# A change to a kernel

A Trainium2 kernel in raw Bass. Each change is traced through the code before it is run; then its result is given, and at the end why.

## The inputs

From the reference program:

~~~python
D_MODEL = 1024
BATCH = 1
SEQ = 512
DEPTH = 1
MEM_LEN = 256
HEAD_DIM = 64
CONV_CH = D_MODEL // 4
ATTN_HEADS = (3 * D_MODEL // 4) // HEAD_DIM
ATTN_WIDTH = ATTN_HEADS * HEAD_DIM
MIX_WIDTH = CONV_CH + ATTN_WIDTH
IN_WIDTH = 2 * CONV_CH + 3 * ATTN_WIDTH
CONV_KERNEL = 31
DILATED_BRANCHES = ((128, 1), (512, 4), (2048, 16))
ROPE_THETA = 10000.0
MEM_HEADS = 4
MEM_HEAD_DIM = D_MODEL // MEM_HEADS
N_GROUPS = 4
EXPERTS_PER_GROUP = 8
N_EXPERTS = N_GROUPS * EXPERTS_PER_GROUP
TOP_K = 2
EXPERT_FF = D_MODEL // 2
DISPATCH_BLOCK = 256
NORM_EPS = 1e-6
LN_EPS = 1e-5
N_HEADS_ATTN = 8
D_ATTN = N_HEADS_ATTN * HEAD_DIM
Q_BLOCK = 128
D_SSM = D_MODEL // 2
SSM_GROUP = 16
N_SSM_GROUPS = D_SSM // SSM_GROUP
SSM_STATE = 64
DT_MIN = 1e-3
DT_MAX = 1e-1
N_EXPERT_GROUPS = 4
N_EXPERTS_2 = N_EXPERT_GROUPS * EXPERTS_PER_GROUP
D_EXPERT = D_MODEL // 4
D_IN_PROJ = 3 * D_ATTN + N_HEADS_ATTN + D_SSM + 2 * D_MODEL
EPS = 1e-6
NEG_INF = -1e30
_drawn_inputs = setup_inputs
def setup_inputs(seed=0):
    out = dict(first_inputs(seed))
    for name, value in second_inputs(seed + 1).items():
        if name != "x":
            out[name + "_2"] = value
    return out
def setup_inputs(seed=0):
    import zlib
    import numpy as np
    out = dict(_drawn_inputs(seed))
    spreads = {}
    factors = {'xattn_norm_g': 4.065,
     'mem_norm_g': 3.891,
     'b_router': 5.224,
     'norm_mix_g_2': 3.472,
     'q_norm_g_2': 8.0,
     'k_norm_g_2': 6.496,
     'ssm_A_re_2': 64.0,
     'ssm_B_re_2': 3.155,
     'ssm_B_im_2': 3.254,
     'b_router_group_2': 28.421,
     'b_router_expert_2': 17.942,
     'b_group': 3.398,
     'norm_ffn_g_2': 5.241}
    for name, (base, spread) in spreads.items():
        noise = np.random.default_rng([zlib.crc32(name.encode()), seed]).standard_normal(out[name].shape)
        drawn = base * np.exp(spread * noise) if base else spread * noise
        out[name] = __import__('jax').numpy.asarray(drawn.astype(out[name].dtype))
    for name, factor in factors.items():
        out[name] = (out[name] * factor).astype(out[name].dtype)
    return out
~~~

## The kernel

This version passes the check below. Parts that the changes do not touch are left out, as marked.

~~~python
import math
from contextlib import ExitStack
import numpy as np
import concourse.bass as bass
from concourse import mybir
P = 128
F32 = mybir.dt.float32
I32 = mybir.dt.int32
ACT = mybir.ActivationFunctionType
ALU = mybir.AluOpType
AX = mybir.AxisListType.X
D = 1024
SEQ = 512
T = SEQ // P
# ... lines 15 to 23 left out
NE = 32
# ... lines 25 to 33 left out
SS = 16
# ... lines 35 to 38 left out
RING = 4
EXPERT_RING = 6
WORK = 12288
# ... lines 42 to 76 left out
def shared_semaphores():
# ... lines 78 to 127 left out
    for what, family, first, n in (("lt", "sp_exp", 3, T), ("lsum", "k_done", 4, T), ("rowtok", "sp_ang", 1, 1),
# ... lines 129 to 146 left out
def recycled_semaphores():
# ... lines 148 to 152 left out
    earlier = ("raw_ready", "rot_c_ready", "swap_used", "rotated", "conv_tap", "conv_turned", "conv_done",
               "ctok_in", "ln_done", "ln_sig", "angles", "ln_var", "ln_rstd", "sines", "swapped_0", "zeros", "zeroed",
               "halves_set", "a1_norm_act", "id_in", "mem_in", "sp_ra", "sp_sin", "x5_max", "x5_norm",
               "g_ready", "gt_turned", "gt_out", "ks_ready", "sp_done", "tab_sin", "g_late")
# ... lines 157 to 160 left out
def build(nc, a, out):
    es = ExitStack()
    with es:
# ... lines 164 to 166 left out
        def S(name):
            name = RECYCLED.get(name, name)
            name = SHARED.get(name, (name, 0))[0]
            if name not in sems:
                sems[name] = es.enter_context(nc.semaphore(name))
            return sems[name]
        def since(name):
            return SHARED.get(name, (name, 0))[1]
        ps = es.enter_context(nc.psum_tensor("ps", [P, 8, 512], F32))
        ring = sb("ring", [P, EXPERT_RING, KD * 512])
        spare = ring[:, RING:EXPERT_RING, :].rearrange("p a n -> p (a n)")
# ... lines 178 to 181 left out
        work = sb("work", [P, WORK])
# ... lines 183 to 186 left out
        junk2 = spare[:, 0:D]
# ... lines 188 to 193 left out
        class Area:
            def __init__(self, start=0):
                self.at = start
            def take(self, *shape):
                n = int(np.prod(shape))
                v = work[:, self.at:self.at + n]
# ... lines 200 to 208 left out
        def end_stage(name, eng):
            stage_n[name] += 1
            eng.drain().then_inc(S("stage_done"), 1)
            eng.wait_ge(S("stage_done"), 3 * stage_n[name])
        def pass_stage(name, eng):
            stage_n[name] += 1
            eng.drain().then_inc(S("stage_done"), 1)
# ... lines 216 to 276 left out
        def load_part(sp, part):
            for i, (nm, w, c0, c1) in enumerate(chunks):
# ... lines 279 to 294 left out
                elif nm[0] == "h":
                    sp.dma_start(place_of(nm).rearrange("p (a n) -> p a n", n=256),
                                 Hm[:, 8 * hf:8 * hf + 8, :].rearrange("p i (c n) -> p (i c) n", c=2)[:, :, 32:288]
# ... lines 298 to 357 left out
        ctok = spare[:, 1024:2048].rearrange("p (t n) -> p t n", t=T)
        big1 = spare[:, 2048:4156]
        cpad = big1[:, 0:1084].rearrange("p (c n) -> p c n", c=2)
        cacc = big1[:, 1084:2108].rearrange("p (c n) -> p c n", c=2)
        mask1 = spare[:, 6208:6208 + 3 * P + SEQ]
        cos_t, sin_t = xn[:, 0, 0:SEQ], xn[:, 0, SEQ:D]
        raw_swapped = lambda f: work[:, 9216 + 512 * (f % 2):9728 + 512 * (f % 2)]
# ... lines 365 to 368 left out
        big2 = spare[:, 4160:6208].rearrange("p (a n) -> p a n", a=2)
        posi = spare[:, 7168:7680].bitcast(I32)
# ... lines 371 to 496 left out
        def stage1_dve(dve):
# ... lines 498 to 528 left out
            dve.drain().then_inc(S("angles"), 1)
# ... lines 530 to 625 left out
        pr1 = lambda i: (junk2 if i % 4 < 2 else work[:, WORK - D:WORK])[:, (i % 2) * 512:(i % 2) * 512 + 512]
        pT1 = lambda hp: (spare[:, 2048:6144] if hp % 2 else kept[:, 2 * T * D:3 * T * D]).rearrange(
            "p (m c q) -> p m c q", m=2, c=4)
        sq1 = lambda hp: spare[:, 7168 + 512 * (hp % 2):7680 + 512 * (hp % 2)]
        var1, rstd1, sd1 = st[:, 56:60], st[:, 60:64], st[:, 24:28]
        memx = work[:, 9216:11264].rearrange("p (m n) -> p m n", m=MT)
        memT = work[:, 9216:11264].rearrange("p (m k n) -> p m k n", m=MT, k=KD)
        def kv(u):
            at = (6144, 3072)[u // 2 % 2] + 512 * (u // 4) + 256 * (u % 2)
            return work[:, at:at + 256]
# ... lines 636 to 800 left out
                                                    scale=col("mem_g", k))
                    last.then_inc(S("m4_out"), 1)
                if i >= 5 and i % 4 == 1 and (i - 5) // 4 < KV_IN_LOOP - 1:
                    keep_kv(act, (i - 5) // 4, loop_bank)
                if i == N1 + 6:
                    keep_kv(act, KV_IN_LOOP - 1, loop_bank)
                if i >= 15 and (i - 15) % 8 == 0:
                    hp = (i - 15) // 8
                    act.wait_ge(S("a1_pv"), since("a1_pv") + hp + 1)
                    nc.scalar.activation(sq1(hp), ps[:, 6, :], ACT.Square).then_inc(S("a1_sq"), 1)
                    nc.scalar.activation(hT[:, 2 + hp, :], ps[:, 6, :], ACT.Identity, scale=col("attn_out_g", hp)).then_inc(
                        S("a1_out"), 1)
            keep_kv(act, KV_IN_LOOP, ps[:, 3, 0:256])
            nc.scalar.activation(sc[:, 0, :], col("log_dt", 0, SS), ACT.Exp).then_inc(S("sp_exp"), 1)
            end_stage("act", act)
        def attn1_pool(pool):
            for j in range(N1):
                if not by_act(j):
                    pool.wait_ge(S("a1_rden"), since("a1_rden") + j + 1)
                    nc.gpsimd.tensor_scalar(pr1(j), pr1(j), rden[:, j:j + 1], None, ALU.mult).then_inc(S("a1_norm"), 1)
            pool.wait_ge(S("nm_var"), since("nm_var") + 1)
            nc.gpsimd.tensor_tensor(rstd1, var1, halves[:, 0:T], ALU.pow).then_inc(S("nm_rstd"), 1)
        def conv_mix_pe(pe):
            for t in range(T):
                pe.wait_ge(S("nm_xn"), since("nm_xn") + t + 1)
            for k in range(2):
                for t in range(T):
                    last = nc.tensor.transpose(ps[:, 4 + k, t * P:t * P + P], ctok[:, t, k * P:k * P + P], ident[:, :])
                last.then_inc(S("nm_turned"), 1)
        def conv_mix_act(act):
            for k in range(2):
                act.wait_ge(S("nm_turned"), since("nm_turned") + k + 1)
                nc.scalar.activation(hT[:, k, :], ps[:, 4 + k, :], ACT.Identity, scale=col("conv_out_g", k)).then_inc(
                    S("m4_out"), 1)
        A5 = Area(kx_end := 5 * 2048)
        pxT = lambda h: (work[:, 0:1024] if h % 2 else big1[:, 0:1024]).rearrange("p (m q) -> p m q", m=MT)
        qx = lambda f: work[:, 512 * f:512 * f + 512] if f < 2 else work[:, 8192 + 512 * f:8704 + 512 * f]
        def mem_act(act):
            s5_scalars_act(act)
            conv_mix_act(act)
        def s5_tables_act(act):
            act.wait_ge(S("sp_tab"), 1)
            nc.scalar.activation(tab_cs, tab_cs, ACT.Sin).then_inc(S("tab_sin"), 1)
        zeros = work[:, WORK - D:WORK]
        Gm = nc.dram_tensor("ssm_g", [P, SS * PAIR], F32).ap()
        Hm = nc.dram_tensor("ssm_h", [P, SS, 2 * 288], F32).ap()
        Tm = nc.dram_tensor("ssm_t", [4, P, 4, 2, 256], F32).ap()
        Km = nc.dram_tensor("ssm_tabs", [P, 3 * SS * CH], F32).ap()
        small = work[:, 8192:9216]
        raw_bc = work[:, 5120:6144]
        B_bar = raw_bc[:, 0:512].rearrange("p (c i n) -> p c i n", c=2, n=16)
        C_raw = raw_bc[:, 512:1024].rearrange("p (c i n) -> p c i n", c=2, n=16)
        sc = small[:, 0:320].rearrange("p (a b) -> p a b", b=SS)
        pw = small[:, 320:608].rearrange("p (c e b) -> p c e b", c=2, b=SS)
        nim = small[:, 608:752].rearrange("p (e b) -> p e b", b=SS)
        prv = small[:, 752:1008].rearrange("p (c e b) -> p c e b", c=2, b=SS)
        tab_cs = work[:, 0:2 * SS * CH].rearrange("p (a s n) -> p a s n", a=2, n=CH)
        tab_r = junk2[:, :].rearrange("p (s n) -> p s n", n=CH)
        by_quad = lambda v: v.rearrange("p (f q) n -> p q f n", q=4)
        B_mask = spare[:, 7168:8192].rearrange("p (c i h n) -> p c i h n", c=2, i=SS, h=2)
        H_buf = spare[:, 3072:5376].rearrange("p (a f c e h n) -> p a f c e h n", a=2, f=2, c=2, e=9, h=2)
        H_tmp = spare[:, 5376:6528].rearrange("p (a f e n) -> p a f e n", a=4, f=2, e=9)
# ... lines 863 to 869 stand in the diff
        def pair_of(n):
            return n // 4 + 4 * (n % 4)
        def s5_scalars_act(act):
            act.wait_ge(S("sp_ra"), 1)
            nc.scalar.activation(sc[:, 3, :], sc[:, 1, :], ACT.Exp).then_inc(S("sp_exp"), 1)
            nc.scalar.activation(sc[:, 15, :], sc[:, 1, :], ACT.Exp, scale=float(STEPS)).then_inc(S("sp_exp"), 1)
            act.wait_ge(S("sp_ang"), 1)
            nc.scalar.activation(sc[:, 5:7, :], sc[:, 5:7, :], ACT.Sin).then_inc(S("sp_sin"), 1)
        def s5_scalars_dve(dve):
            def L(i):
                link("dve", dve, i)
            v = lambda i: sc[:, i, :]
            ar, ai = col("a_re", 0, SS), col("a_im", 0, SS)
            dve.wait_ge(S("sp_exp"), 1)
            L(dve.tensor_tensor(v(1), ar, v(0), ALU.mult))
            dve.sem_inc(S("sp_ra"), 1)
            L(dve.tensor_tensor(v(2), ai, v(0), ALU.mult))
            sin_cos_dve(dve, v(2), v(4), v(5), v(6), True)
            dve.sem_inc(S("sp_ang"), 1)
            dve.wait_ge(S("sp_exp"), 2)
            dve.wait_ge(S("sp_sin"), 1)
            L(dve.tensor_tensor(pw[:, 0, 1, :], v(3), v(5), ALU.mult))
            L(dve.tensor_tensor(pw[:, 1, 1, :], v(3), v(6), ALU.mult))
            L(dve.memset(pw[:, 0, 0, :], 1.0))
            L(dve.memset(pw[:, 1, 0, :], 0.0))
            L(dve.tensor_scalar(v(9), pw[:, 0, 1, :], -1.0, None, ALU.add))
            L(dve.tensor_tensor(v(11), ar, ar, ALU.mult))
            L(dve.tensor_tensor(v(12), ai, ai, ALU.mult))
            L(dve.tensor_tensor(v(11), v(11), v(12), ALU.add))
            L(dve.reciprocal(v(11), v(11)))
            L(dve.tensor_tensor(v(12), v(9), ar, ALU.mult))
            L(dve.tensor_tensor(v(13), pw[:, 1, 1, :], ai, ALU.mult))
            L(dve.tensor_tensor(v(12), v(12), v(13), ALU.add))
            L(dve.tensor_tensor(v(12), v(12), v(11), ALU.mult))
            L(dve.tensor_tensor(v(13), pw[:, 1, 1, :], ar, ALU.mult))
            L(dve.tensor_tensor(v(14), v(9), ai, ALU.mult))
            L(dve.tensor_tensor(v(13), v(13), v(14), ALU.subtract))
            L(dve.tensor_tensor(v(13), v(13), v(11), ALU.mult))
            for n in (1, 2, 4):
                tmp = junk[:, 0:4 * n * SS].rearrange("p (a e b) -> p a e b", a=4, b=SS)
                lo = [pw[:, c, 1:n + 1, :] for c in range(2)]
                by = [pw[:, c, n:n + 1, :].to_broadcast([P, n, SS]) for c in range(2)]
                L(dve.tensor_tensor(tmp[:, 0], lo[0], by[0], ALU.mult))
                L(dve.tensor_tensor(tmp[:, 1], lo[1], by[1], ALU.mult))
                L(dve.tensor_tensor(tmp[:, 2], lo[0], by[1], ALU.mult))
                L(dve.tensor_tensor(tmp[:, 3], lo[1], by[0], ALU.mult))
                L(dve.tensor_tensor(pw[:, 0, n + 1:2 * n + 1, :], tmp[:, 0], tmp[:, 1], ALU.subtract))
                L(dve.tensor_tensor(pw[:, 1, n + 1:2 * n + 1, :], tmp[:, 2], tmp[:, 3], ALU.add))
            L(dve.tensor_scalar(nim[:, :, :], pw[:, 1], -1.0, None, ALU.mult))
            for s in range(STEPS):
                L(dve.tensor_copy(prv[:, :, (s % 2) * 4 + s // 2, :], pw[:, :, STEPS - 1 - s, :]))
            dve.sem_inc(S("sp_done"), 1)
            L(dve.tensor_scalar(v(7), v(2), float(STEPS), None, ALU.mult))
            L(dve.tensor_scalar(v(4), v(7), 1.0 / TWO_PI, ROUND, ALU.mult, ALU.add))
            L(dve.tensor_scalar(v(4), v(4), -ROUND, None, ALU.add))
            for c in split_two_pi():
                L(dve.scalar_tensor_tensor(v(7), v(4), -c, v(7), ALU.mult, ALU.add))
            L(dve.tensor_scalar(v(8), v(7), 3072.0, None, ALU.add))
            L(dve.tensor_scalar(v(8), v(8), -3072.0, None, ALU.add))
            L(dve.tensor_tensor(v(16), v(7), v(8), ALU.subtract))
            full = [P, SS, CH]
            chunk = row("iota_chunk").unsqueeze(1).to_broadcast(full)
            fl = lambda w: w.rearrange("p a b -> p (a b)")
            ts = tab_cs[:, 1]
            turn = work[:, 2048:3072].rearrange("p (s n) -> p s n", n=CH)
# ... lines 935 to 939 left out
        def s5_tables_dve(dve, piece):
# ... lines 941 to 947 left out
            turn = work[:, 2048:3072].rearrange("p (s n) -> p s n", n=CH)
# ... lines 949 to 957 left out
                L(dve.tensor_scalar(fl(ts), fl(ts), -math.pi, math.pi, ALU.max, ALU.min))
                dve.sem_inc(S("sp_tab"), 1)
            else:
                dve.wait_ge(S("sp_exp"), 3)
                L(dve.tensor_copy(tab_r, v(15).unsqueeze(2).to_broadcast(full)))
                L(dve.memset(tab_r[:, :, 0:1], 0.0))
                dve.sem_inc(S("tab_sin"), 1)
        def s5_matrices_pool(pool):
            done = [0]
            def op(ins):
                ins.then_inc(S("pool_chain"), 1)
                done[0] += 1
            def settle():
                pool.wait_ge(S("pool_chain"), done[0])
            tt = nc.gpsimd.tensor_tensor
            halves = (slice(0, 64), slice(64, P))
            after_stage(pool, 2)
            pool.dma_start(raw_bc, a["ssm_bc"]).then_inc(S("bc_in"), 16)
            op(nc.gpsimd.memset(spare[:, 3072:5376], 0.0))
            op(nc.gpsimd.memset(spare[:, 7168:8192], 0.0))
            pool.wait_ge(S("sp_done"), 1)
            pool.wait_ge(S("bc_in"), 16)
            kr, ki = (sc[:, i, :].unsqueeze(2).to_broadcast([P, SS, 16]) for i in (12, 13))
            op(tt(B_tmp[:, 0], B_bar[:, 0], kr, ALU.mult))
            op(tt(B_tmp[:, 1], B_bar[:, 1], ki, ALU.mult))
            op(tt(B_tmp[:, 2], B_bar[:, 1], kr, ALU.mult))
            op(tt(B_tmp[:, 3], B_bar[:, 0], ki, ALU.mult))
            settle()
            op(tt(B_bar[:, 0], B_tmp[:, 0], B_tmp[:, 1], ALU.subtract))
            op(tt(B_bar[:, 1], B_tmp[:, 2], B_tmp[:, 3], ALU.add))
            settle()
            for c in range(2):
                for h, r in enumerate(halves):
                    op(nc.gpsimd.tensor_copy(B_mask[r, c, :, h, :], B_bar[r, c]))
            settle()
            for u in range(8):
                Q, f0 = u // 2, 2 * (u % 2)
                sh = [P, 2, 9, 16]
                cr, ci = (by_quad(C_raw[:, c])[:, Q, f0:f0 + 2, :].unsqueeze(2).to_broadcast(sh) for c in range(2))
                are, nai = (w.rearrange("p e (f q) -> p q f e", q=4)[:, Q, f0:f0 + 2, :].unsqueeze(3).to_broadcast(sh)
                            for w in (pw[:, 0], nim))
                settle()
                op(tt(H_tmp[:, 0], cr, are, ALU.mult))
                op(tt(H_tmp[:, 1], ci, nai, ALU.mult))
                op(tt(H_tmp[:, 2], cr, nai, ALU.mult))
                op(tt(H_tmp[:, 3], ci, are, ALU.mult))
                settle()
                if u >= 2:
                    pool.wait_ge(S(f"h_out{u % 2}"), 16 * (u // 2))
                for h, r in enumerate(halves):
                    op(tt(H_buf[r, u % 2, :, 0, :, h, :], H_tmp[r, 0], H_tmp[r, 1], ALU.add))
                    op(tt(H_buf[r, u % 2, :, 1, :, h, :], H_tmp[r, 2], H_tmp[r, 3], ALU.subtract))
                    if u == 0 and h == 0:
                        resnorm_pool("n5", 0, 1)
                        pool.wait_ge(S("n5_rstd"), since("n5_rstd") + 1)
                settle()
                pool.dma_start(by_quad(Hm)[:, Q, f0:f0 + 2, :],
                               spare[:, 3072 + 1152 * (u % 2):4224 + 1152 * (u % 2)].rearrange("p (f n) -> p f n", f=2)
                               ).then_inc(S(f"h_out{u % 2}"), 16)
                if 1 <= u < T:
                    resnorm_pool("n5", u, u + 1)
                if u == T:
# ... lines 1020 to 1025 stand in the diff
                Q, f0 = u // 2, 2 * (u % 2)
                op(nc.gpsimd.memset(spare[:, 3072 + 1024 * u:4096 + 1024 * u], 0.0))
                sh = [P, 2, 8, 16]
                br, bi = (by_quad(B_bar[:, c])[:, Q, f0:f0 + 2, :].unsqueeze(2).to_broadcast(sh) for c in range(2))
                are, aim = (prv[:, c].rearrange("p e (f q) -> p q f e", q=4)[:, Q, f0:f0 + 2, :].unsqueeze(3).to_broadcast(sh)
                            for c in range(2))
                settle()
                op(tt(G_tmp[:, 0], br, are, ALU.mult))
                op(tt(G_tmp[:, 1], bi, aim, ALU.mult))
                op(tt(G_tmp[:, 2], br, aim, ALU.mult))
                op(tt(G_tmp[:, 3], bi, are, ALU.mult))
                settle()
                area = spare[:, 3072 + 1024 * u:4096 + 1024 * u].rearrange("p (f c e h n) -> p f c e h n", f=2, c=2, e=8, h=2)
                for h, r in enumerate(halves):
                    op(tt(area[r, :, 0, :, h, :], G_tmp[r, 0], G_tmp[r, 1], ALU.subtract))
# ... lines 1041 to 1053 stand in the diff
                pool.dma_start(Tm[s // 2, :, :, s % 2, 32 * s:256], KS[:, :, 0:256 - 32 * s]).then_inc(S("t_out"), 16)
        def s5_late_dve(dve):
            def L(i):
                link("dve", dve, i)
            tt = dve.tensor_tensor
            dve.wait_ge(S("tab_out"), 32)
            dve.wait_ge(S("pool_chain"), since("pool_chain") + 8)
            dve.wait_ge(S("n5_turned"), since("n5_turned") + T)
            L(dve.memset(xn_flat, 0.0))
            for u in range(4, 8):
                Q, f0 = u // 2, 2 * (u % 2)
                sh = [P, 2, 8, 16]
                br, bi = (by_quad(B_bar[:, c])[:, Q, f0:f0 + 2, :].unsqueeze(2).to_broadcast(sh) for c in range(2))
                are, aim = (prv[:, c].rearrange("p e (f q) -> p q f e", q=4)[:, Q, f0:f0 + 2, :].unsqueeze(3).to_broadcast(sh)
                            for c in range(2))
                L(tt(G_tmp_late[:, 0], br, are, ALU.mult))
                L(tt(G_tmp_late[:, 1], bi, aim, ALU.mult))
                L(tt(G_tmp_late[:, 2], br, aim, ALU.mult))
                L(tt(G_tmp_late[:, 3], bi, are, ALU.mult))
                area = xn_flat[:, 1024 * (u - 4):1024 * (u - 3)].rearrange("p (f c e h n) -> p f c e h n", f=2, c=2, e=8, h=2)
                for h, r in enumerate((slice(0, 64), slice(64, P))):
                    L(tt(area[r, :, 0, :, h, :], G_tmp_late[r, 0], G_tmp_late[r, 1], ALU.subtract))
                    L(tt(area[r, :, 1, :, h, :], G_tmp_late[r, 2], G_tmp_late[r, 3], ALU.add))
                dve.sem_inc(S("g_late"), 1)
        def s5_turn_pe(pe, n):
            if n < 8:
                pe.wait_ge(S("g_ready"), n // 2 + 1)
            else:
                pe.wait_ge(S("g_late"), n // 2 - 3)
            if n:
                pe.wait_ge(S("gt_out"), n)
            for b in range(4):
                last = nc.tensor.transpose(ps[:, 6, b * P:b * P + P], G_of(n)[:, b * P:b * P + P], ident[:, :])
            last.then_inc(S("gt_turned"), 1)
            if n % 4 == 3:
                q = n // 4
                pe.wait_ge(S("hq_in"), 32 * (q + 1))
                if q:
                    pe.wait_ge(S("ks_ready"), 2 * q)
                for f in range(4):
# ... lines 1094 to 1100 stand in the diff
            act.wait_ge(S("gt_turned"), n + 1)
            nc.scalar.copy(G_of(n), ps[:, 6, :]).then_inc(S("gt_out"), 1)
            act.wait_ge(S("gt_out"), n + 1)
# ... lines 1104 to 1109 stand in the diff
        NX = MEM_HEADS * T
        XSCALE = (D // MEM_HEADS) ** -0.5
        def xattn_pe(pe):
            pe.wait_ge(S("n5_hd"), since("n5_hd") + T)
            pe.wait_ge(S("n5_ha"), since("n5_ha") + T)
            for c in range(2):
                arrived(pe, f"w_xq{c}")
                if c == 1:
                    pe.wait_ge(S("m4_out"), since("m4_out") + 22)
                for i in range(4):
                    last = accumulate(ps[:, 4 * c + i, :], [(weight(f"w_xq{c}")[:, k, i * P:i * P + P], hT[:, k, :])
                                                            for k in range(KD)])
                    last.then_inc(S("q5_sum"), 1)
                pe.wait_ge(S("q5_sum"), since("q5_sum") + 4 * (c + 1))
                pe.sem_inc(S("w_used0"), 1)
            end_stage("pe", pe)
            for i in range(NX + 2):
                if i < NX:
                    h, t = i // T, i % T
                    if i >= 2:
                        pe.wait_ge(S("x5_probs"), since("x5_probs") + i - 1)
                    accumulate(ps[:, i % 2, 0:MEM], [(qx(2 * h + e)[:, t * P:t * P + P], kx(2 * h + e))
                                                     for e in range(2)]).then_inc(S("x5_scores"), 1)
                j = i - 2
                if j >= 0 and j % T == T - 1:
                    h = j // T
                    pe.wait_ge(S("x5_pT"), since("x5_pT") + j + 1)
                    for e in range(2):
                        if h >= 1:
                            pe.wait_ge(S("x5_out"), since("x5_out") + 2 * h - 1 + e)
                        accumulate(ps[:, 4 + e, :], [(vx(m, 2 * h + e), pxT(h)[:, m, :])
                                                     for m in range(MT)]).then_inc(S("x5_pv"), 1)
                if i < NX:
                    s5_turn_pe(pe, i)
                j = i - 1
                if 0 <= j < NX:
                    pe.wait_ge(S("x5_norm"), since("x5_norm") + j + 1)
                    if j >= 2:
                        pe.wait_ge(S("x5_pT"), since("x5_pT") + j - 1)
                    for m in range(MT):
                        last = nc.tensor.transpose(ps[:, 2 + j % 2, m * P:m * P + P], pr(j)[:, m * P:m * P + P], ident[:, :])
                    last.then_inc(S("x5_turned"), 1)
            end_stage("pe", pe)
        def xattn_act(act):
            for u in (KV_IN_LOOP + 1, KV_IN_LOOP + 2):
                keep_kv(act, u, ps[:, 4 + u % 2, 0:256])
            act.wait_ge(S("tab_out"), 32)
            for f in range(KD):
                act.wait_ge(S("q5_sum"), since("q5_sum") + f + 1)
                nc.scalar.mul(qx(f), ps[:, f, :], -XSCALE)
            end_stage("act", act)
            for i in range(NX + 2):
                if 1 <= i <= NX:
                    s5_turned_act(act, i - 1)
                if i < NX:
                    act.wait_ge(S("x5_max"), since("x5_max") + i + 1)
                    if i >= 2:
                        act.wait_ge(S("x5_turned"), since("x5_turned") + i - 1)
                    nc.scalar.activation(pr(i)[:, 0:MEM], ps[:, i % 2, 0:MEM], ACT.Exp, bias=nmax[:, i:i + 1], scale=-1.0,
                                         accum_out=den[:, i:i + 1]).then_inc(S("x5_probs"), 1)
                if i >= 2 and (i - 2) % T == T - 1:
                    h = (i - 2) // T
# ... lines 1172 to 1216 left out
        RT = work[:, 9728:WORK]
# ... lines 1218 to 1618 left out
        xg = work[:, 0:4 * D].rearrange("p (a n) -> p a n", a=4)
        xTb = work[:, 4 * D:6 * D].rearrange("p (a k s) -> p a k s", a=2, k=KD)
        yb = work[:, 6 * D:8 * D].rearrange("p (a n) -> p a n", a=4)
        gb = work[:, 8 * D:8 * D + 512].rearrange("p (a n) -> p a n", a=2)
        hb = work[:, 8 * D + 512:9 * D].rearrange("p (a n) -> p a n", a=2)
        hTb = work[:, 9 * D:9 * D + 512].rearrange("p (a c s) -> p a c s", a=2, c=2)
# ... lines 1625 to 1648 left out
        def unit_view(ff, at):
            size = KD * ff
            if at < n_extra(ff):
                start = 5632 + size * (n_extra(ff) - 1 - at)
                return work[:, start:start + size]
# ... lines 1654 to 1755 left out
                    nc.scalar.activation(gb[:, i % 2, 0:hw], ps[:, 0, 0:hw], ACT.Silu).then_inc(S(f"silu{m}"), 1)
                if i == 0:
                    n("gtab", 1)
                    nc.scalar.copy(gslot[:, 0:NE], ps[:, 7, 0:NE]).then_inc(S(f"gslot{m}"), 1)
                    n("gslot", 1)
                j = i - 1
                if j >= 0:
                    n("ysum", j + 1)
                    if j >= 4:
                        act.wait_ge(S(f"yadd{m}_{j % 4}"), since(f"yadd{m}_{j % 4}") + 16 * (j // 4))
                    nc.scalar.activation(yb[:, j % 4, :], ps[:, 6 + j % 2, :], ACT.Identity,
                                         scale=gslot[:, expert(j):expert(j) + 1]).then_inc(S(f"yready{m}"), 1)
        def moe_dve(dve, m, ff, gain):
            hw = ff // 2
            n = lambda what, v: dve.wait_ge(S(f"{what}{m}"), since(f"{what}{m}") + v)
            g0 = COLS[gain][0]
            def take_x(j):
                n("xturned", j + 1)
                if j >= 2:
                    n("up", 2 * j - 2)
                dve.tensor_tensor(xTb[:, j % 2, :, :], turned_x,
                                  cols[:, g0:g0 + KD].unsqueeze(2).to_broadcast([P, KD, P]), ALU.mult
                                  ).then_inc(S(f"xready{m}"), 1)
            late_dve(m, 0)
            take_x(0)
            for i in range(NE + 1):
                j = i - 1
                if j >= 0:
                    n("hturned", j + 1)
                    if j >= 2:
                        n("ysum", j - 1)
                    dve.tensor_copy(hTb[:, j % 2, 0:hw // P, :],
                                    ps[:, 4 + j % 2, 0:hw].rearrange("p (c s) -> p c s", s=P)).then_inc(
                        S(f"hTready{m}"), 1)
                if i == 9:
                    late_dve(m, 4)
                if i < NE:
                    n("silu", i + 1)
                    n("up", i + 1)
                    if i >= 2:
                        n("hturned", i - 1)
                    dve.tensor_tensor(hb[:, i % 2, 0:hw], gb[:, i % 2, 0:hw], ps[:, 1, 0:hw], ALU.mult).then_inc(
                        S(f"hready{m}"), 1)
                    if i % 2 == 0 and i // 2 + 1 < NE // 2:
                        take_x(i // 2 + 1)
                if i in (2, 3, 4):
                    late_dve(m, i - 1)
        def moe_pool(pool, m):
            pool.wait_ge(S(f"rowtok{m}"), since(f"rowtok{m}") + 1)
            pool.wait_ge(S(f"hmid{m}"), since(f"hmid{m}") + 16 * T)
            def gather(j):
                if j >= 4:
                    pool.wait_ge(S(f"xturned{m}"), since(f"xturned{m}") + j - 3)
                pool.indirect_dma_start(out=xg[:, j % 4, :], out_offset=None, in_=hmid,
                                        in_offset=bass.IndirectOffsetOnAxis(ap=rowtok[:, j:j + 1], axis=0),
                                        bounds_check=SEQ - 1, oob_is_err=False).then_inc(S(f"xg{m}_{j % 4}"), 16)
            for j in range(4):
                gather(j)
            pool.wait_ge(S(f"xinit{m}"), since(f"xinit{m}") + 16 * T)
            for e in range(NE):
                pool.wait_ge(S(f"yready{m}"), since(f"yready{m}") + e + 1)
                if e >= NG:
                    pool.wait_ge(S(f"yadd{m}_{e % NG}"), since(f"yadd{m}_{e % NG}") + 16 * (e // NG))
# ... lines 1819 to 1824 stand in the diff
                    over_gather(pool, m, rowtok[:, NE // 2:NE // 2 + 1])
                if e == NE - 4:
                    add_rows(pool, m, rowdst[:, NE + NOV:NE + NOV + 1], yb[:, 0, :]).then_inc(S(f"over{m}_store"), 16)
        def added(pool, m):
            for g in range(NG):
                pool.wait_ge(S(f"yadd{m}_{g}"), since(f"yadd{m}_{g}") + 16 * EG)
        def add_rows(pool, m, rows_, src):
            return pool.indirect_dma_start(out=by_half(acc(m)), out_offset=bass.IndirectOffsetOnAxis(ap=rows_, axis=0),
                                           in_=src, in_offset=None, bounds_check=2 * SEQ - 1, oob_is_err=False,
                                           compute_op=ALU.add)
        def over_gather(pool, m, tokens):
            pool.indirect_dma_start(out=xg[:, 0, :], out_offset=None, in_=hmid,
                                    in_offset=bass.IndirectOffsetOnAxis(ap=tokens, axis=0),
                                    bounds_check=SEQ - 1, oob_is_err=False).then_inc(S(f"over{m}_x"), 16)
        def unit_source(ff, kind, wa, wb, wc, e):
            if kind == "d":
                return wc[0, e].rearrange("(h i c) n -> i h (c n)", h=2, c=ff // 2 // P)
            return (wa if kind == "a" else wb)[0, e].rearrange("(p k) n -> p (k n)", p=P)
        def unit_target(ff, kind, at):
            view = unit_view(ff, at)
            return view.rearrange("p (h n) -> p h n", h=2) if kind == "d" else view
        def moe_sp(sp, m, wa, wb, wc, ff):
            def load(at, half=None):
                kind, e = UNITS[at]
                dst, src = unit_target(ff, kind, at), unit_source(ff, kind, wa, wb, wc, expert(e))
                if half is not None:
                    cut = slice(KD * ff // 2 * half, KD * ff // 2 * half + KD * ff // 2)
                    dst, src = dst[:, cut], src[:, cut]
                sp.dma_start(dst, src).then_inc(S(unit_signal(m, ff, at)), 16)
            def rows_sent(tiles):
                sp.wait_ge(S(f"n{m}_turned"), since(f"n{m}_turned") + tiles)
                sp.wait_ge(S(f"hmid{m}"), since(f"hmid{m}") + 16 * tiles)
            def x_sent(tiles):
                sp.wait_ge(S(f"xinit{m}"), since(f"xinit{m}") + 16 * tiles)
            def turned_used():
                sp.wait_ge(S(f"logits{m}"), since(f"logits{m}") + T)
            def first_gathered():
                sp.wait_ge(S(f"xg{m}_0"), since(f"xg{m}_0") + 16)
            if ff == FF1:
                sp.wait_ge(S("w_used0"), since("w_used0") + 14)
                load(1)
                load(2)
                sp.wait_ge(S("x5_pv"), since("x5_pv") + KD)
                sp.wait_ge(S("t_out"), 16 * STEPS)
                load(0)
                for b in range(2):
                    sp.wait_ge(S(f"g_out{b}"), 16 * SS // 2)
                load(3)
                load(4)
                for at in (5, 6):
                    sp.wait_ge(S("w_used0"), since("w_used0") + 10 + at)
                    load(at)
                rows_sent(2)
                load(7, 0)
                x_sent(2)
                load(8, 0)
                rows_sent(4)
                load(7, 1)
                turned_used()
                first_gathered()
                load(9)
                x_sent(4)
                load(8, 1)
# ... lines 1888 to 2040 left out
        sp_ = lambda at, *shape: (lambda v: v if len(shape) == 1 else v.rearrange("p (a b) -> p a b", a=shape[0]))(
            spare[:, at:at + int(np.prod(shape))])
        wk_ = lambda at, *shape: (lambda v: v if len(shape) == 1 else v.rearrange("p (a b) -> p a b", a=shape[0]))(
            work[:, at:at + int(np.prod(shape))])
# ... lines 2045 to 2047 left out
        final_g = work[:, 11264:12288]
        ysT = sp_(3072, NU, SEQ)
        fbuf = spare[:, 5248:5248 + 3 * SEQ].rearrange("p (a n) -> p a n", a=3)
        wf = sb("wf", [P, KD * H2])
        wfv = wf[:, :].rearrange("p (k n) -> p k n", k=KD)
        tabs = work[:, 0:3 * SS * CH]
        tab = lambda i, hf: work[:, SS * CH * i + 512 * hf:SS * CH * i + 512 * hf + 512]
        U2 = work[:, 3072:5120].rearrange("p (i s n) -> p i s n", i=SS, s=4)
        Ut = work[:, 5120:7168].rearrange("p (i q n) -> p i q n", i=SS, q=2)
        Xs = work[:, 7168:9216].rearrange("p (c i n) -> p c i n", c=2, n=CH)
        rot = lambda i: work[:, 9216 + 512 * i:9216 + 512 * i + 512]
        Yst = work[:, 3072:5120].rearrange("p (f t i n) -> p f t i n", f=2, i=4, t=STEPS)
# ... lines 2060 to 2323 left out
        prf = lambda j: (junk2 if j % 4 < 2 else spare[:, 5248:6272])[:, (j % 2) * 512:(j % 2) * 512 + 512]
        bias2 = lambda hp, m: wk_(8192 + 1024 * (hp % 2) + 512 * m, SEQ)
        def pTf(hp, m):
            if hp % 2:
                return ring[:, 0 if m else 3, 2048:4096]
            return work[:, 2048 + 1920 * m:3968 + 1920 * m]
# ... lines 2330 to 2694 left out
            ranks_pe(6)
            moe_pe(pe, 6, FF1)
            over_pe(pe, 6, FF1)
            pe.wait_ge(S("pool_over"), 1)
            for what in OVER_NAMES:
                pe.sem_clear(S(f"over6_{what}"))
            entry_pe(pe)
            s5_pe(pe)
            glu_pe(pe)
            fox_in_pe(pe)
            fox_pe(pe)
            mix2_pe(pe)
            resnorm_pe("r8", "n9", lambda k: mixT[:, k, :], ["w_out_20", "w_out_21"], 1, 9)
            ranks_pe(9)
            moe_pe(pe, 9, FF2)
            over_pe(pe, 9, FF2)
        @block.scalar
        def _(act):
            stage1_act(act)
            attn1_act(act)
            mem_act(act)
            resnorm_act("r3", "n5", "xattn_g")
            s5_tables_act(act)
            xattn_act(act)
            resnorm_act("r5", "n6", "moe_g", 6)
            moe_act(act, 6, FF1)
            over_act(act, 6, FF1)
            entry_act(act)
            s5_act(act)
            glu_act(act)
            fox_in_act(act)
            fox_act(act)
            mix2_act(act)
            resnorm_act("r8", "n9", "ffn2_g", 9)
            moe_act(act, 9, FF2)
            over_act(act, 9, FF2)
        @block.vector
        def _(dve):
            stage1_dve(dve)
            attn1_dve(dve)
            s5_scalars_dve(dve)
            resnorm_dve("r3", "n5", "xattn_g")
            xattn_dve(dve)
            resnorm_dve("r5", "n6", "moe_g", 6)
            slots_dve(6)
            moe_dve(dve, 6, FF1, "moe_g")
            over_dve(dve, 6, FF1, "moe_g")
            entry_dve(dve)
            s5_dve(dve)
            glu_dve(dve)
            fox_in_dve(dve)
            fox_dve(dve)
            mix2_dve(dve)
            resnorm_dve("r8", "n9", "ffn2_g", 9)
            slots_dve(9)
            moe_dve(dve, 9, FF2, "ffn2_g")
            over_dve(dve, 9, FF2, "ffn2_g")
        @block.gpsimd
        def _(pool):
            stage1_pool(pool)
            attn1_pool(pool)
            s5_matrices_pool(pool)
            moe_route_pool(pool, 6, a["wr1"])
# ... lines 2758 to 2763 stand in the diff
            moe_route_pool(pool, 9, a["wr2"])
            moe_pool(pool, 9)
            over_pool(pool, 9)
def columns(v, n):
    return np.asarray(v, np.float32).reshape(n, P).T
def host_arrays(i):
    f = lambda n: np.asarray(i[n])
    cols = np.zeros((P, NCOL), np.float32)
    def put(name, v):
        cols[:, COLS[name][0]:COLS[name][1]] = v
    put("mix_g", columns(f("mix_norm_g")[0], KD))
    put("xattn_g", columns(f("xattn_norm_g")[0], KD))
    put("mem_g", columns(f("mem_norm_g")[0], KD))
    put("moe_g", f("moe_norm_g")[0].reshape(P, KD))
    put("conv_out_g", columns(f("conv_out_g")[0], 2))
    put("attn_out_g", columns(f("attn_out_g")[0], 6))
    put("dw_b", columns(f("conv_dw_b")[0], 2))
    put("dw_w", f("conv_dw_w")[0].reshape(TAPS, 2, P).transpose(2, 1, 0).reshape(P, 2 * TAPS))
    put("mix2_g", columns(f("norm_mix_g_2")[0], KD))
    put("ffn2_g", f("norm_ffn_g_2")[0].reshape(P, KD))
    put("qn_g", np.tile(f("q_norm_g_2")[0], 2).reshape(P, 1))
    put("kn_g", np.tile(f("k_norm_g_2")[0], 2).reshape(P, 1))
    put("ssm_d", f("ssm_D_2")[0].reshape(4, 4, 32).transpose(0, 2, 1).reshape(P, 4))
    put("a_re", columns(f("ssm_A_re_2")[0].reshape(-1), SS))
    put("a_im", columns(f("ssm_A_im_2")[0].reshape(-1), SS))
    put("log_dt", columns(np.repeat(f("ssm_log_dt_2")[0], 64), SS))
    cols[0:H2, COLS["forget_b"][0]] = f("b_forget_2")[0]
    half = np.arange(P) % 32
    put("inv_freq", (1.0 / (10000.0 ** (half.astype(np.float32) * np.float32(2.0 / 64)))).astype(np.float32).reshape(P, 1))
    put("eye32", np.tile(np.eye(32, dtype=np.float32), (4, 1)))
    put("rot_sign", np.where(np.arange(P) % 64 < 32, -1.0, 1.0).reshape(P, 1))
    put("row_half", (2 * SEQ + (np.arange(P) >= SLOT)).astype(np.float32).reshape(P, 1))
    put("sum36", np.tile(np.eye(64, NG + NE, dtype=np.float32), (2, 1)))
    routers = {}
    for i_, (g, r) in enumerate((("group", "router"), ("router_group_2", "router_expert_2"))):
        cols[0:NG + NE, COLS[f"route_c{i_ + 1}"][0]] = np.concatenate([f(f"b_{g}")[0], f(f"b_{r}")[0]])
        padded = np.zeros((D, 64), np.float32)
        padded[:, 0:NG] = f(f"w_{g}")[0]
        padded[:, NG:NG + NE] = f(f"w_{r}")[0]
        routers[f"wr{i_ + 1}"] = padded.reshape(P, KD * 64)
    rows = np.zeros((1, NROW), np.float32)
    def putr(name, v):
        rows[0, ROWS[name][0]:ROWS[name][1]] = v
    putr("ln_g", f("conv_ln_g")[0])
    putr("ln_b", f("conv_ln_b")[0])
    putr("down_g", NG - np.arange(NG))
    putr("down_e", NE - np.arange(NE))
    slot = np.arange(P)
    putr("iota_slot", slot)
    rank_of = rows[0, ROWS["iota_slot"][0]:ROWS["iota_slot"][1]]
    for rank in range(SLOT):
        turn, group = divmod(rank, 8)
        if turn % 2:
            group = 7 - group
        rank_of[32 * (turn // 4) + 4 * group + turn % 4] = rank
    putr("iota_block", SLOT * np.arange(NOV + 1))
    putr("first_row", SLOT * np.arange(NE))
    putr("over_row", SLOT * (NE - 1 - np.arange(NE)))
    putr("over_step", SLOT * np.arange(1, SEQ // SLOT))
    putr("iota_over", np.arange(NOV))
    putr("iota_chunk", np.arange(CH))
    diff = np.arange(P)[:, None] - np.arange(3 * P + SEQ)[None, :] + 3 * P
    c = (np.abs(diff) <= 64).astype(int) + ((np.abs(diff) <= 256) & (diff % 4 == 0)) + (diff % 16 == 0)
# ... lines 2827 to 2851 left out
~~~

## The check

Each version is built for the chip and then run in the instruction-level simulator with its race detector on. The run must end, and the outputs must be finite and agree with the reference within bounds. A version can fail by a data race, a semaphore race, a deadlock, NaN or inf, wrong values, a read of memory that it has not written, or a refusal by the build. The simulator fills memory that was never written with NaN and refuses most reads of bytes that still belong to an earlier tile. The race detector takes semaphore waits and drains, with what follows from them, as order. Queue order serves between TensorE's matmuls and transposes, except in the row-tile case below; on another engine it does not order a compute instruction's write after an earlier compute instruction's read, whatever the distance. It also counts as data races, when nothing orders them, two engines on one PSUM bank and 32-partition quadrant, reads included; two matmuls from different row tiles of one tiling mode into one bank and quadrant; and two Pool instructions in which different Q7 cores both read or both write the same 16 partitions, the cores being counted from each operand's start partition. A wait on an engine's compute instruction covers its earlier compute instructions. Most reads of SBUF or PSUM bytes last written under another tensor's name are refused, padding included.

## Change 1, to the kernel above

~~~diff
--- before.py
+++ after.py
@@ -863,7 +863,7 @@
         G_tmp = work[:, 2048:3072].rearrange("p (a f e n) -> p a f e n", a=4, f=2, e=8)
         G_tmp_late = work[:, 1024:2048].rearrange("p (a f e n) -> p a f e n", a=4, f=2, e=8)
         B_tmp = spare[:, 5376:6400].rearrange("p (a i n) -> p a i n", a=4, n=16)
-        Hq = work[:, 1024:3072].rearrange("p (f c n) -> p f c n", f=4, c=2)
+        Hq = [v.rearrange("p (f n) -> p f n", f=4) for v in (spare[:, 1024:2048], work[:, 1024:2048])]
         KS = work[:, 5120:6144].rearrange("p (q n) -> p q n", q=4)
         def G_of(n):
             return spare[:, 3072 + PAIR * n:3072 + PAIR * (n + 1)] if n < 8 else xn_flat[:, PAIR * (n - 8):PAIR * (n - 7)]
@@ -1020,6 +1020,13 @@
                     pool.wait_ge(S("tab_sin"), 2)
                     pool.dma_start(Km[:, 0:2 * SS * CH], work[:, 0:2 * SS * CH]).then_inc(S("tab_out"), 16)
                     pool.dma_start(Km[:, 2 * SS * CH:3 * SS * CH], junk2[:, :]).then_inc(S("tab_out"), 16)
+            def h_rows(q):
+                if not q:
+                    pool.wait_ge(S("n5_turned"), since("n5_turned") + T)
+                    pool.wait_ge(S("g_late"), 4)
+                    pool.wait_ge(S("tab_out"), 32)
+                for c in range(2):
+                    pool.dma_start(Hq[c], by_quad(Hm)[:, q, :, 288 * c:288 * c + 256]).then_inc(S("hq_in"), 16)
             for b in range(2):
                 pool.wait_ge(S(f"h_out{b}"), 16 * 4)
             for u in range(4):
@@ -1041,13 +1048,11 @@
                     op(tt(area[r, :, 1, :, h, :], G_tmp[r, 2], G_tmp[r, 3], ALU.add))
                 settle()
                 pool.sem_inc(S("g_ready"), 1)
-            pool.wait_ge(S("g_late"), 4)
-            pool.wait_ge(S("tab_out"), 32)
-            for q in range(4):
-                if q:
-                    pool.wait_ge(S("k_done"), q)
-                for c in range(2):
-                    pool.dma_start(Hq[:, :, c, :], by_quad(Hm)[:, q, :, 288 * c:288 * c + 256]).then_inc(S("hq_in"), 16)
+                if u == 1:
+                    h_rows(0)
+            for q in range(1, 4):
+                pool.wait_ge(S("k_done"), q)
+                h_rows(q)
             pool.wait_ge(S("ks_ready"), 8)
             pool.wait_ge(S("zeroed"), 16 * (STEPS - 1))
             for s in range(STEPS):
@@ -1094,7 +1099,7 @@
                     for c in range(2):
                         last = nc.tensor.matmul(ps[32 * f:32 * f + 32, 7, 0:256],
                                                 B_mask[:, c, q + 4 * f, :, :].rearrange("p h n -> p (h n)"),
-                                                Hq[:, f, c, :], start=c == 0, stop=c == 1)
+                                                Hq[c][:, f, :], start=c == 0, stop=c == 1)
                 last.then_inc(S("k_done"), 1)
         def s5_turned_act(act, n):
             i = pair_of(n)
@@ -1104,6 +1109,8 @@
             act.dma_start(Gm[:, PAIR * i:PAIR * i + PAIR], G_of(n)).then_inc(S(f"g_out{n % 2}"), 16)
         def s5_kernel_dve(dve, q):
             dve.wait_ge(S("k_done"), q + 1)
+            if not q:
+                dve.wait_ge(S("g_ready"), 4)
             dve.tensor_copy(KS[:, q, 32:256], ps[:, 7, 32:256]).then_inc(S("ks_ready"), 1)
             dve.scalar_tensor_tensor(KS[:, q, 0:32], col("eye32", 0, 32), col("ssm_d", q), ps[:, 7, 0:32], ALU.mult,
                                      ALU.add).then_inc(S("ks_ready"), 1)
@@ -1819,6 +1826,8 @@
                 add_rows(pool, m, rowdst[:, expert(e):expert(e) + 1], yb[:, e % 4, :]).then_inc(S(f"yadd{m}_{e % NG}"), 16)
                 if e % 2 == 1 and e // 2 + 4 < NE // 2:
                     gather(e // 2 + 4)
+                if e == NE - 10 and m == 9:
+                    pool.drain()
                 if e == NE - 8:
                     pool.wait_ge(S(f"planned{m}"), since(f"planned{m}") + 1)
                     pool.wait_ge(S(f"xturned{m}"), since(f"xturned{m}") + NE // 2 - 3)
@@ -2758,6 +2767,7 @@
             moe_pool(pool, 6)
             over_pool(pool, 6)
             entry_pool(pool)
+            pool.drain()
             fox_in_pool(pool)
             fox_pool(pool)
             mix2_pool(pool)
~~~

### Trace

1. The diff, in order.
 - Hq changes from one view of work 1024:3072 to two: Hq[0] is spare 1024:2048 (c=0), Hq[1] is work 1024:2048 (c=1).
 - A Pool helper `h_rows(q)` is added. For q=0 it waits for `n5_turned`, `g_late` 4 and `tab_out` 32; it issues two DMAs on `hq_in`.
 - `h_rows(0)` runs after the `g_ready` increment of u=1. The old two waits and loop go; q=1..3 keep the wait for `k_done`.
 - The PE matmul into bank 7 reads `Hq[c][:, f, :]`.
 - `s5_kernel_dve(0)` also waits for `g_ready` 4.
 - `pool.drain()` is added in `moe_pool` at e=22 for m=9, and after `entry_pool`.

2. Shapes. Each Hq[c] is 1024 columns split as (f=4, n=256). The source `by_quad(Hm)[:, q, :, 288 * c:288 * c + 256]` is [P, 4, 256]. The matmul's moving operand is [P, 256] as before, and c=0 and c=1 select the same halves. Values and legality do not change.

3. Could the early DMA hit Pool scratch? G_tmp is work 2048:3072 and Pool still uses it for u=2 and u=3. The old Hq covered that range; the new halves stop at 2048. The `area` writes for u=2,3 are spare 5120:7168, and B_mask is spare 7168:8192. Neither meets spare 1024:2048. This closes.

4. Work 1024:2048 has earlier users: the tab_cs half, sent to Km, and G_tmp_late on DVE. `tab_out` 32 covers both table DMAs (16 each). `g_late` 4 comes after the last `L(...)` of u=7 in `s5_late_dve`. Both waits precede the first Hq DMA, as they did before. qx(0), qx(1) and the odd pxT lie in work 0:1024, which does not overlap.

5. Spare 1024:2048 is new ground. Its named earlier use is ctok, read by PE in `conv_mix_pe` after `nm_xn`. `n5_turned` + T is raised by later PE transposes, and a wait on an engine's compute instruction covers its earlier compute instructions, so PE's ctok reads are over. The ctok writers stand before PE through the `nm_xn` waits. Neighbours: junk2 and tab_r are 0:1024; big1 and the even pxT start at 2048; H_buf starts at 3072; B_tmp starts at 5376. Odd pT1 is 2048:6144. The left-out lines could hold another view, such as `pr(j)`, but no printed line puts one at 1024:2048.

6. What overwrites spare 1024:2048 next? MoE units of 4096 columns would fill spare 0:4096 and 4096:8192. In `moe_sp`, `load(0)`, `load(3)` and `load(4)` stand behind `t_out` 16*STEPS. The t_out DMAs are issued after `ks_ready` 8, hence after all four `k_done`, and those follow the last Hq reads. `load(1)` and `load(2)` come earlier, but they cannot target either spare slot: G_of(0) to G_of(7) at 3072:7168 reach into both slots and are only released by the `g_out` waits later. Their exact place is left out; the printed waits are consistent only with ring slots 0 to 3.

7. Can the early wait for `g_late` 4 lock up? Pool now stops with `g_ready` at 2. PE turns n=0,1 need 1 and n=2,3 need 2. At n=3 PE waits for `hq_in` 32. In the passing order `hq_in` also came after `g_late` 4, so `g_late` 4 must be reachable with PE held at n=3, and PE then needs only `g_ready` 2. `s5_late_dve` waits for `tab_out` 32, `pool_chain` and `n5_turned`: the table DMAs and the eight ops lie in earlier Pool code, and `n5_turned` comes from PE before the attention loop. No link leads to u=2. Then `h_rows(0)` issues, Pool does u=2 and u=3 with only its own `settle()`, and `g_ready` reaches 4. The cycle does not form.

8. KS is work 5120:6144, which is the same memory as raw_bc, so KS[:, 0] sits on B_bar. PE can now raise `k_done` 1 while Pool still reads `B_bar` in u=2,3. Would DVE's `tensor_copy(KS[:, q, 32:256], ...)` race with those reads? The added `dve.wait_ge(S("g_ready"), 4)` comes before the first KS write, and Pool raises it after the `settle()` of u=3. DVE's own late B_bar reads went through the linked chain. Later q on DVE inherit the order. Closed by the new wait.

9. Could that DVE wait block Pool? After `h_rows(0)` Pool needs nothing from DVE until it has raised `g_ready` to 4. PE at n=7 wants `ks_ready` 2, which DVE gives once `g_ready` is 4. The chain moves forward.

10. B_mask for the q=0 matmul: Pool wrote it and settled before the H loop, and `hq_in` comes from a DMA issued after that. Hm was complete by the `h_out` waits of 64 each before the u loop. KS writing earlier in time touches no PE operand. PSUM bank 7 at q=0 was last read by ACT as qx(7), before the `end_stage` barrier.

11. `hq_in` counts: q=0 gives 32, and q=1 issues after `k_done` 1, which itself follows PE's wait for 32. PE waits 64, 96 and 128 in turn, each for a full sum, so no partial completions can satisfy a wait. `k_done` q still guards the reuse of Hq. `g_ready` is among the recycled names; its clear is left out. The new waiter sits in `s5_kernel_dve`, before `ks_ready` 8, t_out and everything after it, so a clear at a later stage would follow it. `g_late` 4 is the full total, as before.

12. The two drains only hold Pool until its own earlier instructions finish. At e=22 those earlier waits need no later Pool instruction: the gather of e=21 is already issued, and the e=24 block is still ahead. After `entry_pool` the same holds. They add order and no memory access.

13. Weighing: the riskiest new access is the early Hq load and the early KS write while Pool still reads B_bar. The first is closed by `n5_turned`, `g_late` and `tab_out`, the second by `g_ready` 4. What remains is an unseen user of spare 1024:2048, or an unseen clear of `g_ready`. The forecast is a pass.

Verdict before the run: it passes the check (chance of passing: 86 in 100).

### Result

The version passed the check. It also gave the right result on a Trainium2 chip.

## Why change 1 passed

A near version failed with a data race:

~~~text
RaceCondition: Single-core race (core 0)
WRITE(work) without proper synchronization with prior op READ(work) which is Pool instruction #173, but this WRITE is only synchronized with Pool instructions through #167.
Prior Instruction I-11808 :  PL TensorTensor out=[dt.float32@work_set+2560:[[12288, 128], [1, 256]]] in=[dt.float32@work_set+5136:[[12288, 128], [64, 2], [0, 8], [1, 16]], dt.float32@work_set+9073:[[12288, 128], [4, 2], [16, 8], [0, 16]]] op=AluOpType.mult  update:S[pool_chain]++1
Current Instruction I-9711 : DVE TensorCopy wait:S[k_done]>=1 out=[dt.float32@work_set+5152:[[12288, 128], [1, 224]]] in=[dt.float32@ps_set+3616:[[4096, 128], [1, 224]]]  update:S[ks_ready]++1
~~~

From that version to this one:

~~~diff
--- before.py
+++ after.py
@@ -1110,4 +1110,6 @@
         def s5_kernel_dve(dve, q):
             dve.wait_ge(S("k_done"), q + 1)
+            if not q:
+                dve.wait_ge(S("g_ready"), 4)
             dve.tensor_copy(KS[:, q, 32:256], ps[:, 7, 32:256]).then_inc(S("ks_ready"), 1)
             dve.scalar_tensor_tensor(KS[:, q, 0:32], col("eye32", 0, 32), col("ssm_d", q), ps[:, 7, 0:32], ALU.mult,
~~~

The change issues `h_rows(0)` at `if u == 1:`, so PE can finish the q=0 product while Pool still computes u=2 and u=3. Those trips read `B_bar` at work 5120:5632. `KS` is work 5120:6144, and DVE writes it after `k_done` 1. Before the change, the first Hq load stood after all four trips, so `k_done` implied that Pool had finished reading. Moving the call removes that order.

The near version lacked only `if not q: dve.wait_ge(S("g_ready"), 4)`. Its message fits exactly. The Pool read at work+5136 with +9073 is the `G_tmp[:, 2]` product of u=2. Its second block is 5200:5216, inside the DVE write 5152:5376, which waited only for `k_done` 1. DVE was ordered after Pool #167, not #173. With the wait, the fourth `g_ready` increment follows the last `settle()` of u=3, so every `B_bar` read is complete.

The early Hq load stays clear of the scratch: Hq[0] is spare 1024:2048 and Hq[1] is work 1024:2048, while `G_tmp` keeps work 2048:3072. The old `Hq`, work 1024:3072, would have met it. The deciding rule, that waits or drains, with what follows from them, must cover the last reader before another engine's overwrite, comes from the message and the check. The version also gave the right result on the chip.

The trace in hindsight. The forecast was right. Step 8 decided it: KS lies on `B_bar`, `k_done` 1 no longer implies the end of u=3, and the added `g_ready` wait restores that order. The near run confirms the hazard with a u=2 read. Steps 7 and 9 correctly excluded a lock: n=3 needs `g_ready` 2, n=7 needs `ks_ready` 2. Step 5 left unseen users of spare 1024:2048 open, step 6 inferred where `load(1)` and `load(2)` go, and step 11 left the clear of `g_ready` open; the pass shows no fault from any of the three in the simulator, though it does not show where those loads go.

To carry over. When a load is moved earlier so that a consumer on another engine starts sooner, check each buffer that the consumer's result overwrites for reads that the old, later load had kept in front. Here the `KS` write needed its own wait for the last `B_bar` read.
